# A change to a kernel

A Trainium2 kernel in raw Bass for eight cores. Each change is traced through the code before it is run; then its result is given, and at the end why.

## The inputs

From the reference program:

~~~python
D_MODEL = 1024
BATCH = 4
SEQ = 8192
DEPTH = 1
HEAD_DIM = 64
ATTN_HEADS = 8
KV_HEADS = 2
Q_PER_KV = ATTN_HEADS // KV_HEADS
WINDOW = 128
BLOCK = 128
ATTN_WIDTH = ATTN_HEADS * HEAD_DIM
KV_WIDTH = KV_HEADS * HEAD_DIM
POOL_WINDOWS = (2, 4, 8, 16)
POOL_GROUPS = len(POOL_WINDOWS)
POOL_WIDTH = D_MODEL - ATTN_WIDTH
POOL_GROUP_DIM = POOL_WIDTH // POOL_GROUPS
MIX_WIDTH = ATTN_WIDTH + POOL_WIDTH
IN_WIDTH = ATTN_WIDTH + 2 * KV_WIDTH + POOL_WIDTH
D_FF = ((8 * D_MODEL // 3 + 127) // 128) * 128
N_MOD = 9
ALPHA = (2.0 * DEPTH) ** 0.25
BETA = (8.0 * DEPTH) ** -0.25
LN_EPS = 1e-5
NEG_INF = -1e30
kernel_name = "hybrid_swa_sink_pool_macaron_deepnorm_adaln"
def setup_inputs(seed: int = 0) -> dict:
    key = jax.random.key(seed)
    ks = jax.random.split(key, 24)
    L, D, F = DEPTH, D_MODEL, D_FF
    nrm = lambda k, shape, s: jax.random.normal(k, shape, jnp.float32) * s
    col_scale = jnp.concatenate([
        jnp.ones((ATTN_WIDTH + KV_WIDTH,), jnp.float32),
        jnp.full((KV_WIDTH + POOL_WIDTH,), BETA, jnp.float32)])
    return {
        "x": nrm(ks[0], (BATCH, SEQ, D), 1.0),
        "c": nrm(ks[1], (BATCH, D), 1.0),
        "w_ada": nrm(ks[2], (L, D, N_MOD * D), 0.5 * D ** -0.5),
        "b_ada": nrm(ks[3], (L, N_MOD * D), 0.02),
        "ffn1_w_gate": nrm(ks[4], (L, D, F), D ** -0.5),
        "ffn1_w_up": nrm(ks[5], (L, D, F), BETA * D ** -0.5),
        "ffn1_w_down": nrm(ks[6], (L, F, D), BETA * F ** -0.5),
        "ln1_g": 1.0 + nrm(ks[7], (L, D), 0.02),
        "ln1_b": nrm(ks[8], (L, D), 0.02),
        "w_in": nrm(ks[9], (L, D, IN_WIDTH), D ** -0.5) * col_scale,
        "attn_sinks": nrm(ks[10], (L, ATTN_HEADS), 0.5),
        "pool_w_mix": nrm(ks[11], (L, POOL_GROUPS, POOL_GROUP_DIM, POOL_GROUP_DIM), POOL_GROUP_DIM ** -0.5),
        "pool_scale": 1.0 + nrm(ks[12], (L, POOL_WIDTH), 0.1),
        "w_out": nrm(ks[13], (L, MIX_WIDTH, D), BETA * MIX_WIDTH ** -0.5),
        "ln2_g": 1.0 + nrm(ks[14], (L, D), 0.02),
        "ln2_b": nrm(ks[15], (L, D), 0.02),
        "ffn2_w_gate": nrm(ks[16], (L, D, F), D ** -0.5),
        "ffn2_w_up": nrm(ks[17], (L, D, F), BETA * D ** -0.5),
        "ffn2_w_down": nrm(ks[18], (L, F, D), BETA * F ** -0.5),
        "ln3_g": 1.0 + nrm(ks[19], (L, D), 0.02),
        "ln3_b": nrm(ks[20], (L, D), 0.02),
    }
~~~

## The kernel

This version passes the check below. Parts that the changes do not touch are left out, as marked.

~~~python
import numpy as np
import ml_dtypes
from contextlib import ExitStack
import concourse.bass as bass
import concourse.mybir as mybir
from concourse.bass_utils import run_bass_kernel_spmd
F32 = mybir.dt.float32
BF16 = mybir.dt.bfloat16
U16 = mybir.dt.uint16
ALU = mybir.AluOpType
AF = mybir.ActivationFunctionType
AX = mybir.AxisListType
D = 1024
FF = 2816
NFC = 22
NGRP = 11
# ... lines 17 to 20 left out
ALPHA = 2.0 ** 0.25
LN_EPS = 1e-5
# ... lines 23 to 27 left out
    def __init__(self, name, lo=None, hi=None):
        self.name = name
        self.lo, self.hi = lo, hi
# ... lines 31 to 34 left out
class Op:
    __slots__ = ("eng", "fn", "reads", "writes", "dur", "dma", "nbytes", "waits", "lag", "soft")
    def __init__(self, eng, fn, reads=(), writes=(), dur=0.1, dma=None, nbytes=0, waits=(), lag=0.0):
        self.lag = lag
        self.soft = 0.0
        self.eng, self.fn, self.dur, self.dma, self.nbytes, self.waits = eng, fn, dur, dma, nbytes, waits
        self.reads, self.writes = reads, writes
class Prog:
# ... lines 43 to 53 left out
        self.bufs = []
    def new_sem(self, name):
        self.sems[name] = self.es.enter_context(self.nc.semaphore(name))
        self.dcnt[name] = 0
        return name
    def buf(self, name, lo=None, hi=None):
        b = Buf(name, lo, hi)
        if lo is not None:
            b.over = [o for o in self.bufs if o.lo < hi and lo < o.hi]
            for o in b.over:
                o.over = list(o.over) + [b]
            self.bufs.append(b)
        return b
    def needs(self, op):
        need = {}
        def add(ev):
            if ev is not None and need.get(ev[0], 0) < ev[1]:
                need[ev[0]] = ev[1]
# ... lines 72 to 98 left out
    def emit(self, op):
        t = self.start(op)
        eng = op.eng
# ... lines 102 to 104 left out
        for k, v in self.needs(op).items():
            if k == eng and eng == "pe":
                continue
            if self.waited[eng].get(k, 0) >= v:
                continue
            self.waited[eng][k] = v
            wl.append((k, v))
        if op.dma is not None:
            self.dcnt[op.dma] += 16
            ev = (op.dma, self.dcnt[op.dma])
            if eng == "pool":
                if len(self.sw) >= 16:
                    t = max(t, self.sw[-16])
                self.free_at[eng] = t + 0.9
            else:
# ... lines 120 to 126 stand in the diff
        else:
            self.cnt[eng] += 1
            ev = (eng, self.cnt[eng])
            self.free_at[eng] = t + op.dur
# ... lines 131 to 139 left out
    def flush(self, block):
        qs, sems = self.q, self.sems
        def mk(eng):
            def body(e):
                for wl, fn, ev in qs[eng]:
                    for k, v in wl:
                        e.wait_ge(sems[k], v)
                    ins = fn(e)
                    ins.then_inc(sems[ev[0]], 1 if ev[0] in ENG else 16)
# ... lines 149 to 154 left out
class Ring:
    gives = 0
    def __init__(self, items):
        self.free = list(items)
    def take(self):
        return self.free.pop(0) if self.free else None
    def give(self, x):
        self.free.append(x)
        Ring.gives += 1
class Sched:
    def __init__(self, P):
        self.P = P
        self.live = []
        self.flags = set()
        self.last = None
    def spawn(self, gen, prio):
        self.live.append([gen, None, prio])
        Ring.gives += 1
    def run(self):
        P = self.P
# ... lines 175 to 205 left out
            except StopIteration:
                self.live.remove(s)
def build_program():
    nc = bass.Bass("TRN2", target_bir_lowering=False)
# ... lines 210 to 220 stand in the diff
    w_in = din("w_in_l", [8, 128, 1280])
    sinks_d = din("sinks_b", [128, 8])
    wmix_d = din("pool_w_mix", [4, 128, 128])
    pscale_d = din("pool_scale_p", [128, 4])
# ... lines 225 to 234 left out
    scr_wmo = nc.dram_tensor("scr_wmo", [128, 4, D], BF16).ap()
    scr_x1 = nc.dram_tensor("scr_x1", [TOK_IN, D], F32).ap()
    with ExitStack() as es:
        P = Prog(nc, es)
        S = Sched(P)
        flags = S.flags
        arena = es.enter_context(nc.sbuf_tensor("t_arena", [128, 207872 // 2], BF16))
        def view(lo, shape, dt=BF16):
# ... lines 243 to 245 left out
            nb = n * (4 if dt == F32 else 2)
# ... lines 247 to 254 left out
        class Tile:
            def __init__(self, name, lo, shape, dt=BF16):
                n = 1
                for s in shape:
                    n *= s
                self.ap = view(lo, shape, dt)
                self.buf = P.buf(name, lo, lo + n * (4 if dt == F32 else 2))
                self.name = name
                self.sem_name = None
                self.ring = None
            def sem(self):
                if self.sem_name is None:
                    self.sem_name = P.new_sem("d_" + self.name)
                return self.sem_name
        def sb(name, shape, dt=F32):
            return es.enter_context(nc.sbuf_tensor("t_" + name, list(shape), dt))
        G, W, A0, A1 = 0, 90112, 135168, 152064
        H0, H1, X0, N0, L0 = 168960, 175104, 181248, 193536, 199680
        ident = sb("ident_bf", [128, 128], BF16)
        masks = sb("masks", [128, 3, 128], BF16)
        negf = sb("negf", [128, 128])
        negsink = sb("negsink", [128, 8])
        sinkt = sb("sinkt", [128, 8])
# ... lines 278 to 295 stand in the diff
                self.f = ps[i]
                self.h = ps[i][:].bitcast(BF16)
                self.buf = P.buf(f"ps{i}")
                self.buf.one = True
        banks = [Bank(i) for i in range(8)]
        FB = Ring(banks[0:4])
        XB = Ring(banks[4:8])
        def take(ring):
            while True:
                x = ring.take()
                if x is not None:
                    return x
                yield None
        def until(*keys):
            while not all(k in flags for k in keys):
                yield None
# ... lines 312 to 314 left out
        XR = Ring(xs1)
        NR = Ring([Tile(f"n2b{i}", N0 + i * 2048, [1024]) for i in range(3)])
        def dmaq(eng, out, in_, tile_sem, reads=(), writes=(), nbytes=0, waits=()):
            return Op(eng, lambda e: e.dma_start(out=out, in_=in_), reads, writes, 0.1, tile_sem, nbytes, waits)
        def mm_n(n):
            return max(n / 2400.0, 0.065)
# ... lines 321 to 328 left out
        hTs = [HT("hT0", H0), HT("hT1", H1)]
        aTs = [AT("aT0", A0), AT("aT1", A1)]
        def ln_stats(src, B_src, eps):
            st, B_st = yield from take(st_ring)
# ... lines 333 to 337 left out
            yield Op("pool", lambda e: e.tensor_tensor(out=st[:, 14:15], in0=st[:, 14:15], in1=mhalf[:, 0:1], op=ALU.pow),
                     [B_st, B_mh], [B_st], 1.0)
            yield Op("dve", lambda e: e.tensor_scalar(out=st[:, 15:16], in0=st[:, 12:13], scalar1=st[:, 14:15], scalar2=-1.0,
                                                      op0=ALU.mult, op1=ALU.mult), [B_st], [B_st], 0.21)
            return st, B_st
# ... lines 343 to 349 stand in the diff
            else:
                x = keep
            st, B_st = yield from ln_stats(x.ap, x.buf, LN_EPS)
            while not n2:
# ... lines 354 to 360 stand in the diff
            kc = kcs
            out, src = hT.ap[:, kc, 0:T], bk.h[:, j * 384:j * 384 + T]
            sc, bi = msc[:, 2 * mi + 1, kc:kc + 1], msc[:, 2 * mi, kc:kc + 1]
            rd = [bk.buf, B_msc[2 * mi], B_msc[2 * mi + 1]]
# ... lines 365 to 373 left out
        def transposes(n2s, hT, mi, tag, prio):
            T = len(n2s) * 128
            for r in range(4):
                bk = yield from take(XB)
                def tr(e, r=r, bk=bk):
                    for j in range(2):
                        for b, n2 in enumerate(n2s):
                            ins = e.transpose(out=bk.h[:, j * 384 + b * 128:j * 384 + (b + 1) * 128],
# ... lines 382 to 391 left out
        def load_block(dram, gb, rd=()):
            def mk(x):
                return dmaq("sp", x.ap, dram[gb * 128:(gb + 1) * 128, :], x.sem(), rd, [x.buf], 524288)
            return mk
        def take_n2(k, box):
# ... lines 397 to 400 left out
                b.append(n2)
            Ring.gives += 1
            return n2s
        def pre_ffn1(t, hT, gate=()):
# ... lines 405 to 415 stand in the diff
            yield Op("act", lambda e: e.activation(out=sg[:, 0:T], in_=bg.f[:, 0:T], func=AF.Silu), [bg.buf], [B_sg], 0.19 + T / 1200)
            FB.give(bg)
            yield Op("dve", lambda e: e.tensor_tensor(out=aT.ap[:, fc, 0:T], in0=bu.f[:, 0:T], in1=sg[:, 0:T], op=ALU.mult),
                     [bu.buf, B_sg], [aT.bufs[fc]], (T + 130) / 960)
            FB.give(bu)
            sg_ring.give((sg, B_sg))
            flags.add(key)
        def ffn_mm(bk, w, gu, s2, hT, T):
            def mm(e):
                for kc in range(8):
# ... lines 426 to 442 stand in the diff
            st, B_st = yield from ln_stats(x.ap, x.buf, eps)
            yield act_affine(x.ap, x.ap, st, [x.buf, B_st], [x.buf])
            st_ring.give((st, B_st))
            yield Op("dve", lambda e: e.tensor_tensor(out=x.ap, in0=x.ap, in1=lnt[0].ap, op=ALU.mult), [x.buf, lnt[0].buf], [x.buf], 1.23)
# ... lines 447 to 461 left out
        def load_ln(lnt, i, gate=()):
            yield from until(*gate)
            for k, src in enumerate((lng_d[i], lnb_d[i])):
                yield dmaq("sp", lnt[k].ap, src.partition_broadcast(128), lnt[k].sem(), (), [lnt[k].buf], 524288)
        def add_evac(bk, x, h, key, ring=None):
# ... lines 467 to 470 left out
        def res_load(load, box, ring=None):
# ... lines 472 to 477 left out
        def down_first(aT):
            boxes = [[] for _ in range(3)]
            bks = []
# ... lines 481 to 483 left out
            for fc in range(NFC):
# ... lines 485 to 487 left out
                def mm(e, fc=fc):
                    for b in range(3):
                        for h in range(2):
                            ins = e.matmul(bks[2 * b + h][0].f[:], lhsT=aT.ap[:, fc, b * 128:(b + 1) * 128],
                                           rhs=wd1[fc].ap[:, h * 512:(h + 1) * 512], start=(fc == 0), stop=(fc == NFC - 1))
                    return ins
                yield Op("pe", mm, [aT.bufs[fc], wd1[fc].buf], [b[0].buf for b in bks], 6 * mm_n(512))
            for b in range(3):
# ... lines 496 to 499 left out
                def store(x, gb=b):
                    return dmaq("sp", scr_x1[gb * 128:(gb + 1) * 128, :], x.ap, x.sem(), [x.buf], [B_x1[gb]], 524288)
                S.spawn(after(ln_tail(boxes[b][0], ln1, EPS_POST, ("x1", b), store), ("ev1", 0, b, 0), ("ev1", 0, b, 1)), 1)
            flags.add(("S0", "down", 0))
        def down1(t, aT, tag):
            for b in range(3):
                gb = 3 * t + b
                box = []
                S.spawn(res_load(load_block(x_c, gb), box, XH if tag == "S9" and b == 1 else XR), 2)
                for h in range(2):
                    bk = yield from take(FB)
                    for part in range(2):
                        def mm(e, part=part, h=h, bk=bk, b=b):
                            for fc in range(part * 11, part * 11 + 11):
                                ins = e.matmul(bk.f[:], lhsT=aT.ap[:, fc, b * 128:(b + 1) * 128], rhs=wd1[fc].ap[:, h * 512:(h + 1) * 512],
                                               start=(fc == 0), stop=(fc == NFC - 1))
                            return ins
# ... lines 517 to 521 left out
                def store(x, gb=gb):
                    return dmaq("sp", scr_x1[gb * 128:(gb + 1) * 128, :], x.ap, x.sem(), [x.buf], [B_x1[gb]], 524288)
                S.spawn(after(ln_tail(box[0], ln1, EPS_POST, ("x1", gb), store), ("ev1", t, b, 0), ("ev1", t, b, 1)), 1)
# ... lines 525 to 633 stand in the diff
                if WST[k] < 0:
                    xs = x
                elif WST[k] in WST[:k]:
# ... lines 637 to 639 left out
            XR.give(xs)
            flags.add("wd1_all")
        def fold_one1(k, x):
# ... lines 643 to 659 stand in the diff
            yield dmaq("pool", wmixb.ap, wmix_d.rearrange("g c d -> c g d"), wmixb.sem(), (), [wmixb.buf], 262144)
            bk = yield from take(XB)
            def tr(e):
                for g in range(4):
                    ins = e.transpose(out=bk.h[:, g * 128:(g + 1) * 128], in_=wmixb.ap[:, g, :], identity=ident[:])
                return ins
            yield Op("pe", tr, [wmixb.buf, B_const], [bk.buf], 0.3)
            yield Op("act", lambda e: e.activation(out=wmixT.ap.rearrange("p g n -> p (g n)"), in_=bk.h[:, 0:512], func=AF.Copy),
                     [bk.buf], [wmixT.buf], 0.6)
            XB.give(bk)
# ... lines 670 to 718 stand in the diff
            for i in range(5):
                c = slice(i * 256, (i + 1) * 256)
                jobs.append((scr_win[:, :, c].rearrange("p k n -> k p n"), w_in[:, :, c], 1 << 20, None))
            for j in range(NGRP):
# ... lines 723 to 729 stand in the diff
                cast_evs.setdefault(j, []).append(S.last)
            flags.add("casts")
        cast_evs = {}
        def p1_main():
# ... lines 734 to 739 left out
            for t in range(2, 9):
                yield from until(("t1", t, "hT"))
                yield from gateup1([(hTs[0], aTs[0])], ("T", t))
                if t < 8:
                    S.spawn(pre_ffn1(t + 1, hTs[0]), 2)
                else:
                    S.spawn(pre_ffn1(9, hTs[0]), 2)
# ... lines 747 to 762 stand in the diff
                    bu = yield from take(FB)
                    yield ffn_mm(bu, w, 1, fc % 2, hT, 384)
# ... lines 765 to 775 stand in the diff
        S.spawn(bg_work(), 3)
        S.spawn(casts(), 3)
        win = Tile("win", G, [8, 1280])
# ... lines 779 to 803 left out
        def p2_setup():
            yield from until(("S9", "slot", 2), "bg", "casts")
            evw = cast_evs[None]
            yield dmaq("sp", win.ap, scr_win, win.sem(), (), [win.buf], 2621440, tuple(evw))
# ... lines 808 to 812 left out
            yield dmaq("sp", woa.ap, scr_woa, woa.sem(), [B_woa], [woa.buf], 1048576)
            yield dmaq("sp", wmo.ap, scr_wmo, wmo.sem(), [B_wmo], [wmo.buf], 1048576)
            yield dmaq("sp", amat.ap, amat_d, amat.sem(), (), [amat.buf], 524288)
# ... lines 816 to 823 left out
        def stream2():
            yield from until(("S9", "gu"), "casts", "bg")
            for t in range(NT2):
                for j in range(NGRP):
                    w = yield from take(WR)
                    yield dmaq("sp", w.ap, scr_gu[j].rearrange("p a b c -> p (a b c)"), w.sem(), (), [w.buf], 1048576,
# ... lines 830 to 832 left out
                for h in range(2):
                    for s in range(3):
                        n = 8 if s < 2 else 6
                        w = yield from take(WR)
                        yield dmaq("sp", w.ap[:, 0:n * 512], scr_d[h, s][:, 0:n, :].rearrange("p a b -> p (a b)"), w.sem(),
# ... lines 838 to 843 left out
        def m_pre(t, blocks, gate):
            yield from until(*gate)
            box = [[] for _ in blocks]
# ... lines 847 to 868 left out
                    def mm(e, c=c, bk=bk):
                        for kc in range(8):
                            ins = e.matmul(bk.f[:, 0:T], lhsT=win.ap[:, kc, c * 128:(c + 1) * 128], rhs=hTm.ap[:, kc, 0:T],
                                           start=(kc == 0), stop=(kc == 7))
                        return ins
# ... lines 874 to 907 left out
        def att_block(t, b, gb, par):
# ... lines 909 to 911 left out
            E = yield from take(Et)
# ... lines 913 to 918 left out
                def mm(e, half=half, bks=bks):
                    for ci in range(2):
                        for kv in range(2):
                            ins = e.matmul(bks[kv].f[:, ci * 256:(ci + 1) * 256], lhsT=qT.ap[kv * 64:(kv + 1) * 64, 2 * half + ci, b * 128:(b + 1) * 128],
                                           rhs=kT[par].ap[kv * 64:(kv + 1) * 64, b:b + 2, :].rearrange("p a n -> p (a n)"), start=True, stop=True)
                    return ins
# ... lines 925 to 1054 left out
        def c_main():
            yield from until("p2mem")
            S.spawn(c_pre(0, ()), 1)
            for t in range(NT2):
# ... lines 1059 to 1070 left out
                            def mm(e, bk=bk, gu=gu, s2=s2, wv=wv, T=T):
                                for kc in range(8):
                                    ins = e.matmul(bk.f[:, 0:T], lhsT=wv[:, kc, gu, s2 * 128:(s2 + 1) * 128], rhs=hTc.ap[:, kc, 0:T],
                                                   start=(kc == 0), stop=(kc == 7))
                                return ins
# ... lines 1076 to 1082 left out
                for h in range(2):
# ... lines 1084 to 1087 left out
                    for b, gb in enumerate(blocks):
                        bk = yield from take(FB)
                        for s in range(3):
                            n = 8 if s < 2 else 6
                            def mm(e, s=s, n=n, bk=bk, b=b, wv=wvs[s]):
                                for i in range(n):
                                    fc = s * 8 + i
                                    ins = e.matmul(bk.f[:], lhsT=aT2.ap[:, fc, b * 128:(b + 1) * 128], rhs=wv[:, i, :], start=(fc == 0),
                                                   stop=(fc == NFC - 1))
                                return ins
# ... lines 1098 to 1101 left out
                        if h == 1:
                            def store(x, gb=gb):
                                return dmaq("sp", out_c[(gb - 1) * 128:gb * 128, :], x.ap, x.sem(), [x.buf], [], 524288)
# ... lines 1105 to 1128 left out
def _consts():
    ident = np.eye(128, dtype=np.float32)
# ... lines 1131 to 1146 left out
            for tpp in range(max(t - w + 1, 0), t + 1):
                a_first[1, g, tpp, t] += 1.0 / cnt
            a_first[1, g, t, t] -= 1.0
    return ident, masks, neg, a_gen, a_first
# ... lines 1151 to 1156 stand in the diff
    f32 = lambda a: np.ascontiguousarray(np.asarray(a, dtype=np.float32))
    x = f32(x)
    c = f32(c)
    if "nc" not in _NC_CACHE:
        _NC_CACHE["nc"] = build_program()
    nc = _NC_CACHE["nc"]
    ident, masks, neg, a_gen, a_first = _consts()
    bf = ml_dtypes.bfloat16
    w_in_p = f32(w_in[0])
    w_in_p = np.concatenate([w_in_p[:, :512].reshape(D, 2, 4, 64).transpose(0, 2, 1, 3).reshape(D, 512), w_in_p[:, 512:]], axis=1)
    w_out_p = f32(w_out[0])
# ... lines 1168 to 1176 stand in the diff
        "ln2_g": f32(ln2_g[0]).reshape(1, -1), "ln2_b": f32(ln2_b[0]).reshape(1, -1),
        "ln3_g": f32(ln3_g[0]).reshape(1, -1), "ln3_b": f32(ln3_b[0]).reshape(1, -1),
        "w_in_l": np.ascontiguousarray(w_in_p).reshape(8, 128, 1280), "w_out_l": w_out_p,
        "sinks_b": np.ascontiguousarray(np.broadcast_to(f32(attn_sinks[0]).reshape(1, 8), (128, 8))),
# ... lines 1181 to 1184 left out
    in_maps = []
    for core in range(8):
        b, half = core // 2, core % 2
        own = x[b, half * TOK_OWN:(half + 1) * TOK_OWN]
# ... lines 1189 to 1195 stand in the diff
        m["amat"] = np.ascontiguousarray(am.transpose(1, 0, 2)).astype(bf)
        in_maps.append(m)
    if _NC_CACHE.get("maps_only"):
        return in_maps
# ... lines 1200 to 1205 left out
~~~

## The check

Each version is built for the chip and then run in the instruction-level simulator with its race detector on. The run must end, and the outputs must be finite and agree with the reference within bounds. A version can fail by a data race, a semaphore race, a deadlock, NaN or inf, wrong values, a read of memory that it has not written, or a refusal by the build. The simulator fills memory that was never written with NaN and refuses most reads of bytes that still belong to an earlier tile.

## Change 1, to the kernel above

~~~diff
--- before.py
+++ after.py
@@ -120,7 +120,7 @@
                 self.free_at[eng] = t + 0.4
             t0 = max(self.dma_at[eng], t)
             busy = any(self.dma_at[o] > t0 for o in ENG if o != eng)
-            self.dma_at[eng] = t0 + op.nbytes / (150e3 if busy else 285e3)
+            self.dma_at[eng] = t0 + op.nbytes / (150e3 if busy else 285e3 if eng == "pool" else 340e3)
             self.fin[ev] = self.dma_at[eng] + 2.5
             if eng == "pool":
                 self.sw.append(self.fin[ev])
@@ -210,11 +210,10 @@
     def din(name, shape, dt=F32):
         return nc.dram_tensor(name, list(shape), dt, kind="ExternalInput").ap()
     x_c = din("x_c", [TOK_IN, D])
-    c_c = din("c_c", [128, 8])
-    w_ada = din("w_ada_l", [9, 8, 128, D])
-    b_ada_r = din("b_ada_r", [9, D])
+    c_row = din("c_row", [1, D])
+    w_adat = din("w_ada_t", [9, 8, 128, D])
     b_ada = din("b_ada_p", [128, 72])
-    wgu_d = [din("ffn1_w_gu", [NGRP, 8, 128, 512]), din("ffn2_w_gu", [NGRP, 8, 128, 512])]
+    wgu_d = [din("ffn1_w_gu", [NGRP, 4, 128, 1024]), din("ffn2_w_gu", [NGRP, 8, 128, 512])]
     wdn = [din("ffn1_w_down", [FF, D]), din("ffn2_w_down", [FF, D])]
     lng_d = [din("ln1_g", [1, D]), din("ln2_g", [1, D]), din("ln3_g", [1, D])]
     lnb_d = [din("ln1_b", [1, D]), din("ln2_b", [1, D]), din("ln3_b", [1, D])]
@@ -278,18 +277,18 @@
         msc = sb("msc", [128, 6, 8])
         biasp = sb("biasp", [128, 72])
         pscale = sb("pscale", [128, 4])
-        ct = sb("ct", [128, 8])
-        csb = sb("csb", [128, 8], BF16)
+        gcol = sb("gcol", [128, 8])
+        ghl = sb("ghl", [128, 2, 8], BF16)
         mhalf = sb("mhalf", [128, 4])
         NST = 8
         stt = sb("stt", [128, NST, 16])
         sgt = sb("sg", [128, 2, 384], BF16)
         att_s = sb("att_s", [128, 2, 4, 8])
         print("sbuf bytes remaining/partition:", nc.sbuf_bytes_remaining)
-        B_const, B_cs, B_mh = P.buf("const"), P.buf("cs"), P.buf("mhalf")
+        B_const, B_mh, B_gcol, B_ghl = P.buf("const"), P.buf("mhalf"), P.buf("gcol"), P.buf("ghl")
         B_msc = [P.buf(f"msc{i}") for i in range(6)]
         B_sink = P.buf("sink")
-        s_const, s_ct, B_ct = P.new_sem("d_const"), P.new_sem("d_ct"), P.buf("ct")
+        s_const = P.new_sem("d_const")
         ps = [es.enter_context(nc.psum_tensor(f"ps{i}", [128, 512], F32)) for i in range(8)]
         class Bank:
             def __init__(self, i):
@@ -343,7 +342,7 @@
         def act_affine(out, src, st, reads, writes, dur=1.24):
             return Op("act", lambda e: e.activation(out=out, in_=src, func=AF.Identity, scale=st[:, 14:15], bias=st[:, 15:16]),
                       reads, writes, dur)
-        def mod_block(load, n2, key, keep=None):
+        def mod_block(load, n2, key, keep=None, back=False):
             if keep is None:
                 x = yield from take(XR)
                 yield load(x)
@@ -354,7 +353,7 @@
                 yield None
             yield act_affine(n2[0].ap, x.ap, st, [x.buf, B_st], [n2[0].buf])
             st_ring.give((st, B_st))
-            if keep is None:
+            if keep is None or back:
                 XR.give(x)
             flags.add(key)
         def hT_evac(bk, kcs, T, hT, mi, key, j, r):
@@ -405,11 +404,15 @@
             yield from until("mh", *gate)
             box = [[] for _ in range(3)]
             for i in range(3):
-                S.spawn(mod_block(load_block(x_c, 3 * t + i), box[i], ("n1", t, i)), 2)
+                if t < 2:
+                    S.spawn(mod_block(None, box[i], ("n1", t, i), keep=x_first[3 * t + i], back=True), 2)
+                else:
+                    S.spawn(mod_block(load_block(x_c, 3 * t + i), box[i], ("n1", t, i)), 2)
             n2s = yield from take_n2(3, box)
             yield from until(*[("n1", t, i) for i in range(3)])
             yield from transposes(n2s, hT, 0, ("t1", t), 2)
         wgu = [Tile(f"wgu{j}", G + j * 8192, [8, 2, 256]) for j in range(NGRP)]
+        wguq = [[P.buf(f"wgu{j}_{q}", G + j * 8192 + q * 2048, G + (j + 1) * 8192 - (3 - q) * 2048) for q in range(4)] for j in range(NGRP)]
         wd1 = [Tile(f"wd{k}", W + k * 2048, [1024]) for k in range(NFC)]
         def silu_evac(fc, bg, bu, aT, T, key):
             sg, B_sg = yield from take(sg_ring)
@@ -426,17 +429,24 @@
                     ins = e.matmul(bk.f[:, 0:T], lhsT=w.ap[:, kc, gu, s2 * 128:(s2 + 1) * 128], rhs=hT.ap[:, kc, 0:T],
                                    start=(kc == 0), stop=(kc == 7))
                 return ins
-            return Op("pe", mm, [w.buf] + hT.bufs, [bk.buf], 8 * mm_n(T))
+            return Op("pe", mm, wguq[wgu.index(w)] + hT.bufs, [bk.buf], 8 * mm_n(T))
         def gateup1(pairs, tag):
-            for fc in range(NFC):
-                w = wgu[fc // 2]
+            lag = 6 * (len(pairs) - 1)
+            for step in range(NFC + lag):
                 for q, (hT, aT) in enumerate(pairs):
+                    fc = step - lag * q
+                    if not 0 <= fc < NFC:
+                        continue
+                    w = wgu[fc // 2]
+                    if len(pairs) > 1:
+                        yield from until(("t1", 9 + q, "hT"))
                     bg = yield from take(FB)
                     yield ffn_mm(bg, w, 0, fc % 2, hT, 384)
                     bu = yield from take(FB)
                     yield ffn_mm(bu, w, 1, fc % 2, hT, 384)
                     S.spawn(silu_evac(fc, bg, bu, aT, 384, (tag, "aT", q, fc)), 0)
-                if fc % 2 == 1:
+                fc = step - lag
+                if fc >= 0 and fc % 2 == 1:
                     flags.add((tag, "slot", fc // 2))
             flags.add((tag, "gu"))
         def ln_tail(x, lnt, eps, key, store=None):
@@ -525,109 +535,117 @@
             flags.add((tag, "down", t))
         def load_small():
             yield Op("dve", lambda e: e.memset(mhalf[:], -0.5), [], [B_mh], 0.1)
+            yield Op("dve", lambda e: e.memset(msc[:], 0.0), [], B_msc, 0.1)
+            yield Op("dve", lambda e: e.memset(gcol[:], 0.0), [], [B_gcol], 0.1)
             flags.add("mh")
-            yield dmaq("act", ct[:], c_c, s_ct, (), [B_ct], 4096)
             lst = [(biasp[:], b_ada), (ident[:], ident_d), (masks[:], masks_d), (negf[:], negf_d), (sinkt[:], sinks_d),
                    (pscale[:], pscale_d)]
+            yield dmaq("act", csr0.ap, c_row.partition_broadcast(128), csr0.sem(), (), [csr0.buf], 524288)
             for i, (dst, src) in enumerate(lst):
                 yield dmaq("act", dst, src, s_const, (), [], 4096)
             B_const.last_w = (s_const, P.dcnt[s_const])
-            flags.add("small")
+            yield Op("act", lambda e: e.activation(out=csr0.ap, in_=csr0.ap, func=AF.Silu), [csr0.buf], [csr0.buf], 2.6)
+            flags.add("csr0")
             yield Op("dve", lambda e: e.tensor_scalar_mul(out=negsink[:], in0=sinkt[:], scalar1=-1.0), [B_const], [B_sink], 0.1)
-        def cs_gen():
-            yield from until("small")
-            yield Op("act", lambda e: e.activation(out=csb[:], in_=ct[:], func=AF.Silu), [B_ct], [B_cs], 1.5)
-            flags.add("cs")
-        ada0 = [Tile(f"ada0_{k}", A0 + k * 4096, [2, 1024]) for k in range(8)]
+        csr0 = Tile("csr0", L0 + 4096, [1024], F32)
+        ada0 = [Tile(f"ada0_{lo}_{k}", lo + k * 4096, [1024], F32) for lo in (A0, A1) for k in range(4)] + \
+               [Tile(f"ada0_{8 + k}", G + 16384 + k * 4096, [1024], F32) for k in range(8)]
+        x_first = []
+        def mod_dot(t, csr, out, B_out, lag=0.0):
+            return Op("dve", lambda e: e.scalar_tensor_tensor(out=t.ap, in0=t.ap, scalar=1.0, in1=csr.ap, op0=ALU.mult, op1=ALU.mult,
+                                                              accum_out=out), [t.buf, csr.buf, B_out], [t.buf, B_out], 1.28, lag=lag)
+        def mod_bias(sec, slot):
+            out, bi = msc[:, slot, :], biasp[:, sec * 8:sec * 8 + 8]
+            if slot % 2 == 0:
+                return Op("dve", lambda e: e.tensor_tensor(out=out, in0=out, in1=bi, op=ALU.add), [B_msc[slot], B_const], [B_msc[slot]], 0.17)
+            return Op("dve", lambda e: e.scalar_tensor_tensor(out=out, in0=out, scalar=1.0, in1=bi, op0=ALU.add, op1=ALU.add),
+                      [B_msc[slot], B_const], [B_msc[slot]], 0.17)
+        def ada_load(t, sec, j):
+            return dmaq("sp", t.ap, w_adat[sec][j], t.sem(), (), [t.buf], 524288)
+        def first_loads():
+            for i in range(3):
+                x = XR.take()
+                yield load_block(x_c, i)(x)
+                x_first.append(x)
+            flags.add("x0")
+            S.spawn(pre_ffn1(0, hTs[0]), 1)
+            S.spawn(ada_first(), 1)
+            for i in range(16):
+                yield ada_load(ada0[i], i // 8, i % 8)
+                if i in (8, 10, 12, 14):
+                    yield from gu_piece(0, (i - 8) // 2)
+                flags.add(("ada0", i))
+            for j in range(1, NGRP):
+                if j == 2:
+                    for i in range(3):
+                        x = yield from take(XR)
+                        yield load_block(x_c, 3 + i)(x)
+                        x_first.append(x)
+                    S.spawn(pre_ffn1(1, hTs[1]), 2)
+                for q in range(4):
+                    yield from gu_piece(j, q)
+                if j == 8:
+                    flags.add("gu1_some")
+            flags.add("gu1_all")
         def ada_first():
-            bk = yield from take(FB)
-            for i in range(8):
-                t = ada0[i]
-                yield dmaq("pool", t.ap, w_ada[i // 4][2 * (i % 4):2 * (i % 4) + 2].rearrange("k p n -> p k n"), t.sem(), (), [t.buf], 1048576)
-            flags.add("ada0_loads")
-            yield from until("cs")
-            for i in range(8):
-                def mm(e, i=i):
-                    for k in range(2):
-                        kc = 2 * (i % 4) + k
-                        for d in range(8):
-                            c = (i // 4) * 8 + d
-                            ins = e.matmul(bk.f[:, c:c + 1], lhsT=ada0[i].ap[:, k, d * 128:(d + 1) * 128], rhs=csb[:, kc:kc + 1],
-                                           start=(i == 0 and k == 0 and d == 0), stop=(i == 7 and k == 1 and d == 7), skip_group_check=True)
+            yield from until("csr0")
+            for i in range(16):
+                yield from until(("ada0", i))
+                yield mod_dot(ada0[i], csr0, msc[:, i // 8, i % 8:i % 8 + 1], B_msc[i // 8])
+                if i % 8 == 7:
+                    yield mod_bias(i // 8, i // 8)
+        gst = Ring([Tile(f"gst{k}", W + k * 4096, [1024], F32) for k in range(8)])
+        def gu_piece(j, q):
+            st = yield from take(gst)
+            yield dmaq("sp", st.ap, wgu_d[0][j, q], st.sem(), (), [st.buf], 524288)
+            S.spawn(gu_cast(st, j, q), 2)
+        def gu_cast(st, j, q):
+            out = wgu[j].ap[:, 2 * q:2 * q + 2].rearrange("p k g n -> p (k g n)")
+            if j > 0 and q % 2 == 1:
+                yield Op("dve", lambda e: e.tensor_copy(out=out, in_=st.ap), [st.buf], [wguq[j][q]], 0.75, lag=3.0)
+            else:
+                yield Op("act", lambda e: e.activation(out=out, in_=st.ap, func=AF.Copy), [st.buf], [wguq[j][q]], 1.24, lag=3.0 if j else 0.0)
+            gst.give(st)
+        def gate_row(sec, gate, gate_tile, scale):
+            yield Op("dve", lambda e: e.tensor_tensor(out=gcol[:], in0=gcol[:], in1=biasp[:, sec * 8:sec * 8 + 8], op=ALU.add),
+                     [B_gcol, B_const], [B_gcol], 0.17)
+            yield Op("dve", lambda e: e.tensor_copy(out=ghl[:, 0, :], in_=gcol[:]), [B_gcol], [B_ghl], 0.15)
+            yield Op("dve", lambda e: e.tensor_tensor(out=ghl[:, 1, :], in0=gcol[:], in1=ghl[:, 0, :], op=ALU.subtract), [B_gcol, B_ghl], [B_ghl], 0.17)
+            yield Op("dve", lambda e: e.memset(gcol[:], 0.0), [], [B_gcol], 0.1)
+            for h in range(2):
+                bk = yield from take(XB)
+                def mm(e, h=h, bk=bk):
+                    for j in range(4):
+                        for i in range(2):
+                            ins = e.matmul(bk.f[:, j * 128:(j + 1) * 128], lhsT=ghl[:, i, 4 * h + j:4 * h + j + 1].to_broadcast([128, 128]), rhs=ident[:],
+                                           start=(i == 0), stop=(i == 1))
                     return ins
-                yield Op("pe", mm, [ada0[i].buf, B_cs], [bk.buf], 16 * 0.04)
-            for k in range(2):
-                yield ada_out(bk, 8 * k, k, k)
-            FB.give(bk)
-            flags.add("ada0")
-        def ada_out(bk, col, sec, slot):
-            if slot % 2 == 0:
-                return Op("dve", lambda e: e.tensor_tensor(out=msc[:, slot, :], in0=bk.f[:, col:col + 8], in1=biasp[:, sec * 8:sec * 8 + 8],
-                                                           op=ALU.add), [bk.buf, B_const], [B_msc[slot]], 0.15)
-            return Op("dve", lambda e: e.scalar_tensor_tensor(out=msc[:, slot, :], in0=bk.f[:, col:col + 8], scalar=1.0,
-                                                              in1=biasp[:, sec * 8:sec * 8 + 8], op0=ALU.add, op1=ALU.add),
-                      [bk.buf, B_const], [B_msc[slot]], 0.15)
-        def ada_section(sec, stages, slot=None, gate=None, gate_tile=None, lag=15.0, loaded=False):
-            bks = []
-            for h in range(1 if gate is None else 2):
-                bks.append((yield from take(XB)))
-            bk = bks[0]
+                yield Op("pe", mm, [B_ghl, B_const], [bk.buf], 0.6)
+                yield Op("act", lambda e, h=h, bk=bk: e.activation(out=gate_tile.ap[:, h * 512:(h + 1) * 512], in_=bk.f[:], func=AF.Copy, scale=scale),
+                         [bk.buf], [gate_tile.buf], 0.6)
+                XB.give(bk)
+            flags.add(("gate", gate))
+        def ada_dots(sec, stages, csr, outs, B_out, lag, free=()):
             n = len(stages)
-            def ld(kc):
-                t = stages[kc % n]
-                return dmaq("pool", t.ap, w_ada[sec][kc], t.sem(), (), [t.buf], 524288)
-            for kc in range(0 if loaded else min(n, 8)):
-                yield ld(kc)
-            for kc in range(8):
-                t = stages[kc % n]
-                def mm(e, kc=kc, t=t):
-                    if gate is not None:
-                        for h in range(2):
-                            ins = e.matmul(bks[h].f[:], lhsT=csb[:, kc:kc + 1].to_broadcast([128, 128]), rhs=t.ap[:, h * 512:(h + 1) * 512],
-                                           start=(kc == 0), stop=(kc == 7))
-                        return ins
-                    for d in range(8):
-                        ins = e.matmul(bk.f[:, d:d + 1], lhsT=t.ap[:, d * 128:(d + 1) * 128], rhs=csb[:, kc:kc + 1],
-                                       start=(kc == 0 and d == 0), stop=(kc == 7 and d == 7), skip_group_check=True)
-                    return ins
-                yield Op("pe", mm, [t.buf, B_cs], [b.buf for b in bks], 8 * 0.04 if gate is None else 0.43, lag=lag)
-                if kc + n < 8:
-                    yield ld(kc + n)
-            if gate is None:
-                yield ada_out(bk, 0, sec, slot)
-                XB.give(bk)
-                flags.add(("msc", slot))
-            else:
-                yield dmaq("sp", gate_tile.ap, b_ada_r[sec:sec + 1, :].partition_broadcast(128), gate_tile.sem(), (), [gate_tile.buf], 524288)
-                for h in range(2):
-                    hs = slice(h * 512, (h + 1) * 512)
-                    yield Op("dve", lambda e, h=h, hs=hs: e.tensor_tensor(out=gate_tile.ap[:, hs], in0=bks[h].f[:], in1=gate_tile.ap[:, hs], op=ALU.add),
-                             [bks[h].buf, gate_tile.buf], [gate_tile.buf], 0.69)
-                    XB.give(bks[h])
-                flags.add(("gate", gate))
-        def fold_op(out, src, gt, scale, rd, wr, lag=10.0):
-            return Op("dve", lambda e: e.scalar_tensor_tensor(out=out, in0=src, scalar=scale, in1=gt.ap, op0=ALU.mult, op1=ALU.mult),
-                      rd, wr, 1.25, lag=lag)
-        g1stage = [Tile(f"g1s{k}", W + 22528 + k * 2048, [1024]) for k in range(8)]
+            for j in range(min(n, 8)):
+                yield ada_load(stages[j], sec, j)
+            for j in range(8):
+                yield mod_dot(stages[j % n], csr, outs[:, j:j + 1], B_out, lag)
+                if j + n < 8:
+                    yield ada_load(stages[j % n], sec, j + n)
+        def fold_op(out, src, gt, rd, wr, lag=10.0, eng="dve"):
+            return Op(eng, lambda e: e.tensor_tensor(out=out, in0=src, in1=gt.ap, op=ALU.mult), rd, wr, 1.25 if eng == "dve" else 2.4, lag=lag)
+        g1stage = [Tile(f"g1s{k}", W + 32768 + k * 4096, [1024], F32) for k in range(3)]
         gate1 = Tile("gate1", L0, [1024], F32)
         wst = [Tile(f"wst{i}", W + 24576 + i * 4096, [1024], F32) for i in range(5)] + [Tile("wst5", L0 + 4096, [1024], F32)]
         WST = (0, 1, 2, 3, 4, 0, 1, 2, 3, 4, 0, 1, 2, 1, 3, 2, 4, 3, 5, 4, -1, 5)
-        def gu_load(j):
-            return dmaq("pool", wgu[j].ap.rearrange("p k g n -> p k (g n)"), wgu_d[0][j].rearrange("k p n -> p k n"), wgu[j].sem(), (), [wgu[j].buf], 2097152)
-        def load_gu1():
-            yield from until("ada0_loads")
-            for j in range(NGRP):
-                if j == 7:
-                    flags.add("gu1_some")
-                    yield from until("g1loads")
-                yield gu_load(j)
         def fold_wd1():
-            yield from until("gu1_some", "cs")
-            for kc in range(8):
-                t = g1stage[kc]
-                yield dmaq("pool", t.ap, w_ada[2][kc], t.sem(), (), [t.buf], 524288)
-            flags.add("g1loads")
-            yield from ada_section(2, g1stage, gate=0, gate_tile=gate1, lag=3.0, loaded=True)
+            yield from until("gu1_some")
+            yield from ada_dots(2, g1stage, csr0, gcol, B_gcol, 2.0)
+            yield from gate_row(2, 0, gate1, 0.5 / ALPHA)
+            yield from until("gu1_all")
+            while len(gst.free) < 8:
+                yield None
             xs = None
             for k in range(NFC):
                 x = wst[WST[k]] if WST[k] >= 0 else (yield from take(XR))
@@ -643,17 +661,18 @@
             yield dmaq("sp", x.ap, wdn[0][k * 128:(k + 1) * 128, :], x.sem(), (), [x.buf], 524288)
             if k > 0:
                 yield from until(("wd1", k - 1))
-            yield fold_op(wd1[k].ap, x.ap, gate1, 0.5 / ALPHA, [x.buf, gate1.buf], [wd1[k].buf], 0.0)
+            yield fold_op(wd1[k].ap, x.ap, gate1, [x.buf, gate1.buf], [wd1[k].buf], 0.0, "pool" if k % 3 == 2 else "dve")
             flags.add(("wd1", k))
-        adas = [Tile(f"adas{k}", A1 + k * 2048, [1024]) for k in range(3)]
-        gateb = Tile("gateb", A1 + 6144, [1024], F32)
-        fst = Tile("fst", A1 + 10240, [1024], F32)
+        csr1 = Tile("csr1", A1, [1024])
+        adas = [Tile(f"adas{k}", A1 + 2048 + k * 4096, [1024], F32) for k in range(2)]
+        gateb = Tile("gateb", A1 + 10240, [1024], F32)
         fout = Tile("fout", A1 + 14336, [1024])
-        fst2 = Tile("fst2", A1, [1024], F32)
-        fout2 = Tile("fout2", H1 + 4096, [1024])
-        wmixb = Tile("wmixb", H1, [4, 128])
-        wmixT = Tile("wmixT", H1 + 1024, [4, 128])
-        wmoo = Tile("wmoo", H1 + 2048, [1024])
+        fst = Tile("fst", H1, [1024], F32)
+        wmixb = Tile("wmixb", H1 + 4096, [4, 128])
+        wmixT = Tile("wmixT", H1 + 5120, [4, 128])
+        dlane = [(Tile("dl0", A1, [1024], F32), Tile("do0", A1 + 4096, [1024])),
+                 (Tile("dl1", A1 + 6144, [1024], F32), fout),
+                 (fst, Tile("do2", H1 + 4096, [1024]))]
         B_woa, B_wmo, B_win = P.buf("scr_woa"), P.buf("scr_wmo"), P.buf("scr_win")
         B_d2, B_gu2 = P.buf("scr_d2"), [P.buf(f"scr_gu{j}") for j in range(NGRP)]
         def wmix_prep():
@@ -670,49 +689,57 @@
         def fold_wout():
             for c in range(4):
                 yield dmaq("sp", fst.ap, w_out[c], fst.sem(), (), [fst.buf], 524288)
-                yield fold_op(fout.ap, fst.ap, gateb, 1.0 / ALPHA, [fst.buf, gateb.buf], [fout.buf])
+                yield fold_op(fout.ap, fst.ap, gateb, [fst.buf, gateb.buf], [fout.buf], 6.0)
                 yield dmaq("sp", scr_woa[:, c, :], fout.ap, fout.sem(), [fout.buf], [], 262144)
                 B_woa.last_w = S.last
             for g in range(4):
                 yield dmaq("sp", fst.ap, w_out[4 + g], fst.sem(), (), [fst.buf], 524288)
-                yield Op("dve", lambda e, g=g: e.tensor_scalar(out=fst.ap, in0=fst.ap, scalar1=pscale[:, g:g + 1], scalar2=1.0 / ALPHA,
-                                                               op0=ALU.mult, op1=ALU.mult), [fst.buf, B_const], [fst.buf], 0.7, lag=10.0)
-                yield fold_op(fout.ap, fst.ap, gateb, 1.0, [fst.buf, gateb.buf], [fout.buf])
+                yield Op("dve", lambda e, g=g: e.tensor_scalar_mul(out=fst.ap, in0=fst.ap, scalar1=pscale[:, g:g + 1]), [fst.buf, B_const], [fst.buf], 0.75, lag=6.0)
+                yield fold_op(fout.ap, fst.ap, gateb, [fst.buf, gateb.buf], [fout.buf], 6.0)
+                bks = []
                 for h in range(2):
                     bk = yield from take(XB)
                     yield Op("pe", lambda e, g=g, h=h, bk=bk: e.matmul(bk.f[:], lhsT=wmixT.ap[:, g, :], rhs=fout.ap[:, h * 512:(h + 1) * 512],
                                                                        start=True, stop=True), [wmixT.buf, fout.buf], [bk.buf], 0.3, lag=4.0)
-                    yield Op("act", lambda e, h=h, bk=bk: e.activation(out=wmoo.ap[:, h * 512:(h + 1) * 512], in_=bk.f[:], func=AF.Copy),
-                             [bk.buf], [wmoo.buf], 0.6)
+                    bks.append(bk)
+                for h, bk in enumerate(bks):
+                    yield Op("act", lambda e, h=h, bk=bk: e.activation(out=fout.ap[:, h * 512:(h + 1) * 512], in_=bk.f[:], func=AF.Copy),
+                             [bk.buf], [fout.buf], 0.6)
                     XB.give(bk)
-                yield dmaq("sp", scr_wmo[:, g, :], wmoo.ap, wmoo.sem(), [wmoo.buf], [], 262144)
+                yield dmaq("sp", scr_wmo[:, g, :], fout.ap, fout.sem(), [fout.buf], [], 262144)
                 B_wmo.last_w = S.last
             flags.add("wout")
         def bg_work():
             yield from until(("S0", "down", 1))
+            yield dmaq("pool", csr1.ap, c_row.partition_broadcast(128), csr1.sem(), (), [csr1.buf], 524288)
             yield from wmix_prep()
-            yield from ada_section(5, adas, gate=1, gate_tile=gateb)
+            yield Op("act", lambda e: e.activation(out=csr1.ap, in_=csr1.ap, func=AF.Silu), [csr1.buf], [csr1.buf], 1.24, lag=5.0)
+            yield from ada_dots(5, adas, csr1, gcol, B_gcol, 6.0)
+            yield from gate_row(5, 1, gateb, 1.0 / ALPHA)
             S.spawn(fold_wout(), 3)
             for sec, slot in ((3, 2), (4, 3), (6, 4), (7, 5)):
-                yield from ada_section(sec, adas, slot=slot)
+                yield from ada_dots(sec, adas, csr1, msc[:, slot, :], B_msc[slot], 6.0)
+                yield mod_bias(sec, slot)
+                flags.add(("msc", slot))
+            yield from ada_dots(8, adas, csr1, gcol, B_gcol, 6.0)
             yield from until("wout")
-            yield from ada_section(8, adas, gate=2, gate_tile=gateb)
+            yield from gate_row(8, 2, gateb, 0.25 / ALPHA)
             flags.add("ada_done")
-            for ln in range(2):
+            for ln in range(3):
                 S.spawn(fold_wd2(ln), 3)
-            yield from until("wd2_0", "wd2_1")
+            yield from until("wd2_0", "wd2_1", "wd2_2")
             flags.add("bg")
         def fold_wd2(ln):
-            fs, fo = ((fst, fout), (fst2, fout2))[ln]
-            for k in range(ln, NFC, 2):
+            fs, fo = dlane[ln]
+            for k in range(ln, NFC, 3):
                 yield dmaq("sp", fs.ap, wdn[1][k * 128:(k + 1) * 128, :], fs.sem(), (), [fs.buf], 524288)
-                yield fold_op(fo.ap, fs.ap, gateb, 0.25 / ALPHA, [fs.buf, gateb.buf], [fo.buf], 6.0)
+                yield fold_op(fo.ap, fs.ap, gateb, [fs.buf, gateb.buf], [fo.buf], 6.0)
                 yield dmaq("sp", scr_d[:, k // 8, :, k % 8, :].rearrange("h p n -> p h n"), fo.ap.rearrange("p (h n) -> p h n", n=512),
                            fo.sem(), [fo.buf], [], 262144)
                 d2_evs[ln] = S.last
             flags.add(f"wd2_{ln}")
         d2_evs = {}
-        lanes = [(P.buf(f"lane{i}"), P.new_sem(f"d_lane{i}")) for i in range(2)]
+        lanes = [P.new_sem(f"d_lane{i}") for i in range(16)]
         def casts():
             yield from until(("S0", "down", 1))
             jobs = []
@@ -723,7 +750,7 @@
                 jobs.append((scr_gu[j].rearrange("p k g n -> k p (g n)"), wgu_d[1][j], 1 << 21, j))
             t0 = max(P.free_at.values())
             for i, (dst, src, nb, j) in enumerate(jobs):
-                op = dmaq("pool", dst, src, lanes[i % 2][1], (), [], nb)
+                op = dmaq("pool", dst, src, lanes[i], (), [], nb)
                 op.soft = t0
                 t0 += nb / 90e3
                 yield op
@@ -747,16 +774,19 @@
                     S.spawn(pre_ffn1(10, hTs[1], ("bg", ("t1", 9, "hT"))), 2)
                 yield from until((("T", t), "aT", 0, 21))
                 yield from down1(t, aTs[0], ("T", t))
-            yield from until(("t1", 9, "hT"), ("t1", 10, "hT"), "bg")
+            yield from until(("t1", 9, "hT"), "bg")
             yield from gateup1([(hTs[0], aTs[0]), (hTs[1], aTs[1])], "S9")
             yield from until(("S9", "aT", 0, 21), ("S9", "aT", 1, 21))
             for t in (9, 10):
                 yield from down1(t, aTs[t - 9], "S9")
             flags.add("p1")
         def gateup1_gated(pairs, tag, _):
-            for fc in range(NFC):
-                w = wgu[fc // 2]
+            for step in range(NFC + 4):
                 for q, (hT, aT) in enumerate(pairs):
+                    fc = step - 4 * q
+                    if not 0 <= fc < NFC:
+                        continue
+                    w = wgu[fc // 2]
                     yield from until(("t1", q, "hT"))
                     bg = yield from take(FB)
                     yield ffn_mm(bg, w, 0, fc % 2, hT, 384)
@@ -765,11 +795,7 @@
                     S.spawn(silu_evac(fc, bg, bu, aT, 384, (tag, "aT", q, fc)), 0)
             flags.add((tag, "gu"))
         S.spawn(load_small(), 0)
-        S.spawn(cs_gen(), 0)
-        S.spawn(pre_ffn1(0, hTs[0]), 1)
-        S.spawn(pre_ffn1(1, hTs[1]), 2)
-        S.spawn(ada_first(), 1)
-        S.spawn(load_gu1(), 2)
+        S.spawn(first_loads(), 1)
         S.spawn(fold_wd1(), 3)
         S.spawn(load_ln(ln1, 0, ("wd1_all",)), 2)
         S.spawn(p1_main(), 4)
@@ -1151,6 +1177,9 @@
 def gu_layout(g, u):
     v = np.stack([g.reshape(8, 128, NGRP, 256), u.reshape(8, 128, NGRP, 256)], axis=3)
     return np.ascontiguousarray(v.transpose(2, 0, 1, 3, 4)).reshape(NGRP, 8, 128, 512)
+def gu_pieces(g, u):
+    v = gu_layout(g, u).reshape(NGRP, 4, 2, 128, 512)
+    return np.ascontiguousarray(v.transpose(0, 1, 3, 2, 4)).reshape(NGRP, 4, 128, 1024)
 def kernel(x, c, w_ada, b_ada, ffn1_w_gate, ffn1_w_up, ffn1_w_down, ln1_g, ln1_b,
            w_in, attn_sinks, pool_w_mix, pool_scale, w_out, ln2_g, ln2_b,
            ffn2_w_gate, ffn2_w_up, ffn2_w_down, ln3_g, ln3_b):
@@ -1168,9 +1197,9 @@
     w_out_p = np.concatenate([w_out_p[:512].reshape(2, 4, 64, D).transpose(1, 0, 2, 3).reshape(512, D), w_out_p[512:]], axis=0)
     w_out_p = np.ascontiguousarray(w_out_p).reshape(8, 128, D)
     shared = {
-        "w_ada_l": np.ascontiguousarray(f32(w_ada[0]).reshape(8, 128, 9, D).transpose(2, 0, 1, 3)), "b_ada_r": f32(b_ada[0]).reshape(9, D),
+        "w_ada_t": np.ascontiguousarray(f32(w_ada[0]).reshape(D, 9, 8, 128).transpose(1, 2, 3, 0)),
         "b_ada_p": np.ascontiguousarray(f32(b_ada[0]).reshape(72, 128).T),
-        "ffn1_w_gu": gu_layout(f32(ffn1_w_gate[0]), f32(ffn1_w_up[0])), "ffn2_w_gu": gu_layout(f32(ffn2_w_gate[0]), f32(ffn2_w_up[0])),
+        "ffn1_w_gu": gu_pieces(f32(ffn1_w_gate[0]), f32(ffn1_w_up[0])), "ffn2_w_gu": gu_layout(f32(ffn2_w_gate[0]), f32(ffn2_w_up[0])),
         "ffn1_w_down": f32(ffn1_w_down[0]),
         "ffn2_w_down": f32(ffn2_w_down[0]),
         "ln1_g": f32(ln1_g[0]).reshape(1, -1), "ln1_b": f32(ln1_b[0]).reshape(1, -1),
@@ -1189,7 +1218,7 @@
         halo = x[b, TOK_OWN - 128:TOK_OWN] if half == 1 else x[b, 0:128]
         m = dict(shared)
         m["x_c"] = np.ascontiguousarray(np.concatenate([halo, own], axis=0))
-        m["c_c"] = np.ascontiguousarray(c[b].reshape(8, 128).T)
+        m["c_row"] = np.ascontiguousarray(c[b].reshape(1, D))
         m["neg_first"] = neg if half == 0 else np.zeros((128, 128), np.float32)
         af = a_first if half == 0 else a_gen
         am = np.concatenate([af.reshape(8, 128, 128), a_gen.reshape(8, 128, 128)], axis=0)
~~~

### Trace

**Step 1. Inventory, in diff order.**
- `emit`: only the modelled DMA rate changes.
- Inputs: `c_row`, `w_adat` and the `gu_pieces` layout replace `c_c`, `w_ada`, `b_ada_r`.
- Small SBUF: `gcol`, `ghl` replace `ct`, `csb`.
- `mod_block`: `back`; `pre_ffn1` takes `x_first` for t<2.
- `wguq`: four quarter buffers per gate/up slot; `ffn_mm` reads them.
- `gateup1` and `gateup1_gated`: the second pair lags by 6 or 4 chunks.
- `load_small`: memsets of `msc` and `gcol`, then `csr0` and its Silu; `cs_gen` goes.
- `ada_first`: matmuls and `ada_out` become VectorE `mod_dot` and `mod_bias`; the flag `"ada0"` goes and `("ada0", i)` appears.
- `first_loads`, `gu_piece`, `gu_cast`, `gst` replace `load_gu1`.
- `gate_row`, `ada_dots`, `fold_op`: gates by dot and identity matmul; some folds move to GpSimd.
- Background tiles move; three `fold_wd2` lanes; 16 cast semaphores.
- Host layouts.

**Step 2. Layouts.** `w_ada` becomes `[9, 8, 128, D]` with input features last. For section s and j, partition p holds the weights of output j*128+p, so a dot with the broadcast `csr0` gives the column layout that `biasp` has. `gu_pieces` turns `(11,4,2,128,512)` into `(11,4,128,2,512)`, and piece q holds kc 2q and 2q+1. The cast writes `wgu[j].ap[:, 2*q:2*q+2]`, 1024 bf16 values or 2048 bytes. Quarter q=0 spans j*8192 to +2048, and q=3 spans +6144 to +8192. These agree.

**Step 3. Does the gate row matmul lose sums?** In one bank, j=0 issues i=0 with start and i=1 without, then j=1 starts. The Trainium skill's PSUM page says that start clears bits over the whole bank but no data. Group j=0 is complete by then, so its values stay. The output is `ghl` summed against `ident`, each row the gate vector. High and low bf16 halves keep it precise. `gcol` is zeroed afterwards, ready for the next `accum_out`. Sound.

**Step 4. Startup space.** `ada0` 0 to 3 end at A0+16384, 4 to 7 at A1+16384, and 8 to 15 cover G+16384 to G+49152, which are slots j=2 to 5. Piece j=0 is interleaved and writes only G to G+8192. Casts of j=2 come after all sixteen loads, eight further pieces and three x loads, plus a lag of 3. `P.buf` records the overlap. The modelled dots at 1.28 per tile keep up with 524288/340e3 = 1.54 per load, so they are likely emitted before those casts. `gst` covers W to W+32768 and `g1s` W+32768 to W+45056, the region's end. `wst` overlaps both, but `fold_wd1` finishes its dots and then waits until `len(gst.free)` is 8.

**Step 5. Ring of x tiles.** X0 to N0 is 12288 bytes, three tiles. `first_loads` takes three. Each returns through `if keep is None or back`. At j=2 three more are taken, before `pre_ffn1(1)` is spawned. The indices 3*t+i are 0 to 2 and 3 to 5. No cycle appears here.

**Step 6. Lagged gate/up.** For S9, lag is 6 and steps run 0 to 27. Step 0 does q=0 fc=0; step 6 does q=0 fc=6 and q=1 fc=0; step 27 does q=1 fc=21. The slot flag uses step-6, so slot 10 is flagged after q=1's chunk 21. `until(("t1", 9 + q, "hT"))` precedes each take, so no bank is held across the wait. The gated form ends at step 25 likewise.

**Step 7. Background space.** `csr1` A1 to +2048, `adas` +2048 to +10240, `gateb` +10240 to +14336, `fout` +14336 to +16384. `dl0`, `do0` and `dl1` fill A1 to +10240 and are loaded only after the last `ada_dots` and `gate_row(8...)`. `fst` and `do2` use H1 to +6144; `do2` is reached after `"wout"`. `pre_ffn1(10, ...)` still waits on `"bg"`, which now needs all three lanes. The casting load of `csr1` is issued on `pool`, as the Trainium skill's DMA page requires. Sixteen jobs use `lanes[0]` to `lanes[15]`, one semaphore each. The use of `d2_evs` by `stream2` is left out, so whether the third lane's event is awaited cannot be read.

**Step 8. GpSimd folds.** For k%3==2 `tensor_tensor` reads fp32 SBUF and writes bf16 SBUF; no PSUM operand is involved. `until(("wd1", k - 1))` keeps emission order, and cross-engine waits come from `needs`. Legal.

**Step 9. Who orders the first read of `msc`?** `hT_evac` has `rd = [bk.buf, B_msc[2 * mi], B_msc[2 * mi + 1]]`. Dependencies are computed at emission, so a reader emitted before `mod_bias` takes the last writer then known. Formerly that writer could only be `ada_out`, with `flags.add("ada0")` after it. Now `load_small` emits `memset(msc[:], 0.0)` with writes `B_msc` before `flags.add("mh")`, and `pre_ffn1` waits only on `"mh"` and its empty gate.

The times: the three x loads land after roughly 5 to 13 modelled microseconds, then LN, then transposes. Sixteen `ada0` loads and four pieces follow on the same queue, 20 × 1.54 = 31 more. The first evacuation is therefore ready well before `mod_bias(1, 1)` is emitted.

Is there a gate? `transposes` shows none before its matmul, and `hT_evac` none in its printed start; lines 365 to 373, 382 to 391 and the body of `run` are left out. Two kinds of gate could have protected the old code, and neither survives. A wait on `"ada0"` would never be met, since only `("ada0", i)` tuples are added. A readiness test on written buffers would be met early by the memset. No printed flag added in both versions marks the end of `ada_first` in time.

**Step 10. Consequence.** If the evacuation is emitted after the memset alone, its scale and bias are zero or partial dots. The later `mod_dot` then waits as a write after a read, so there is no race and no NaN, only a first `hT` with wrong modulation for t = 0, perhaps t = 1. The result is finite.

**Step 11. Weighing.** Layout, gate rows, space and ring accesses close on printed lines. The open fault is the first read of `msc` in `hT_evac`: the memset supplies a false early writer and the old completion flag is gone. The forecast is wrong values; a wait on `"ada0"` in an unseen line would never be met. A pass would need an unseen ordering that survives both edits.

Verdict before the run: it gives wrong values (chance of passing: 40 in 100).

### Result

The version passed the check.

## Why change 1 passed

A near version failed with a semaphore race:

~~~text
SemaphoreRace: SP (I-26678) waits for semaphore $106 d_lane0 >= 112, which can be met by Pool (I-25418) (incremented it to 112) and also by Pool (I-25436) (incremented it to 128): on hardware the wait may pass after either.
~~~

From that version to this one:

~~~diff
--- before.py
+++ after.py
@@ -740,5 +740,5 @@
             flags.add(f"wd2_{ln}")
         d2_evs = {}
-        lanes = [(P.buf(f"lane{i}"), P.new_sem(f"d_lane{i}")) for i in range(2)]
+        lanes = [P.new_sem(f"d_lane{i}") for i in range(16)]
         def casts():
             yield from until(("S0", "down", 1))
@@ -751,5 +751,5 @@
             t0 = max(P.free_at.values())
             for i, (dst, src, nb, j) in enumerate(jobs):
-                op = dmaq("pool", dst, src, lanes[i % 2][1], (), [], nb)
+                op = dmaq("pool", dst, src, lanes[i], (), [], nb)
                 op.soft = t0
                 t0 += nb / 90e3
~~~

The place most easily broken is the Pool cast queue. `casts()` makes 5 + 11 = 16 jobs, emitted with no reads and no writes, so their buffers order nothing between them. The passing version gives each its own semaphore: `lanes = [P.new_sem(f"d_lane{i}") for i in range(16)]`, used as `lanes[i]`. Each then rises only to 16, and a wait for 16 has one possible source.

The near version keeps `lanes[i % 2][1]`. Lane 0 serves i = 0, 2, ..., 14, eight jobs, ending at 128. The value 112 is the seventh, i = 12 (j = 7), and 128 is i = 14 (j = 9). The message names that: SP's wait for `d_lane0 >= 112` can be met by I-25418 or I-25436. The waiter is likely a `scr_gu[j]` load in `stream2`.

The rule comes from the message and the DMA page: DMAs finish independently, and two in flight on one semaphore can fill each other's count, seen on trn2 as stale data. The page asks for one semaphore per in-flight slot.

The two-lane lines also stand in the starting kernel, which passed. Beside the casts, its Pool queue also carried the `w_ada` loads of `bg_work`, which reused stages that PE had to read first. Those waits may have ordered the casts; the printed lines do not prove it.

The trace in hindsight. Step 9 went wrong. It assumed that `hT_evac` would be emitted after `memset(msc[:], 0.0)` and before `mod_bias`, and turned a missing printed gate into the forecast of wrong values; the passing run refutes wrong values beyond the bounds. The starting kernel showed that some unseen ordering existed: there too `pre_ffn1` waited only on "mh", with 8 MiB of `w_ada` loads still to come, and it passed. The removed `flags.add("ada0")` was not that ordering: no deleted line waits on it, and a left-out wait on it would now never be met. The claim that only two kinds of gate could have protected the old code rested on lines that are left out. Which mechanism ordered the evacuation, and whether it still holds after the memset, is not settled by the printed lines.

Step 7 counted `lanes[0]` to `lanes[15]` but never asked why two were not enough. `dmaq("pool", dst, src, lanes[i], (), [], nb)` beside `lanes[i % 2][1]` shows it: empty reads and writes, so no buffer orders the eight jobs on one semaphore.

Step 4 also miscounts. After the sixteen `ada0` loads, only the four pieces of j = 1 precede j = 2, not eight, since j = 0's pieces are interleaved at i = 8, 10, 12 and 14.

To carry over. When a change moves work off a DMA queue, check each semaphore shared by DMAs that no dependency orders: a wait for an intermediate count that can be met by one increment and also by another, as in the message, is a race; ordering the later increments after it or after the increments that it counts, or giving each in-flight DMA its own semaphore, cures it.
